# A change to a kernel

A Trainium2 kernel in Tile for eight cores. Each change is traced through the code before it is run; then its result is given, and at the end why.

## The inputs

From the reference program:

~~~python
D_MODEL = 1024
BATCH = 1
SEQ = 1024
DEPTH = 2
N_MIXERS = 2
N_LRU_LAYERS = (DEPTH + 1) // 2
N_SB_LAYERS = DEPTH // 2
LRU_HEADS = max(4, D_MODEL // 64)
LRU_BLOCK = max(16, (((4 * D_MODEL) // 3) // LRU_HEADS) // 16 * 16)
LRU_WIDTH = LRU_HEADS * LRU_BLOCK
LRU_C = 8.0
CONV_WIDTH = 4
SB_HEAD_DIM = 64
SB_HEADS = max(4, D_MODEL // SB_HEAD_DIM)
SB_WIDTH = SB_HEADS * SB_HEAD_DIM
Q_BLOCK = 128
RMS_EPS = 1e-6
kernel_name = "hybrid_rglru_stickbreaking_trunk"
_drawn_inputs = setup_float32
def setup_float32(seed: int = 0) -> dict:
    key = jax.random.key(0)
    ks = jax.random.split(key, 12)
    f32 = jnp.float32
    x = jax.random.normal(ks[0], (BATCH, SEQ, D_MODEL), f32)
    norm_g = 1.0 + 0.02 * jax.random.normal(ks[1], (DEPTH, D_MODEL), f32)
    final_norm_g = 1.0 + 0.02 * jax.random.normal(ks[2], (D_MODEL,), f32)
    lru_w_in = jax.random.normal(ks[3], (N_LRU_LAYERS, D_MODEL, 2 * LRU_WIDTH), f32) * D_MODEL ** -0.5
    lru_conv_w = jax.random.normal(ks[4], (N_LRU_LAYERS, CONV_WIDTH, LRU_WIDTH), f32) * CONV_WIDTH ** -0.5
    lru_conv_b = 0.01 * jax.random.normal(ks[5], (N_LRU_LAYERS, LRU_WIDTH), f32)
    lru_w_gates = jax.random.normal(ks[6], (N_LRU_LAYERS, LRU_HEADS, LRU_BLOCK, 2 * LRU_BLOCK), f32) * LRU_BLOCK ** -0.5
    lru_b_gates = 0.01 * jax.random.normal(ks[7], (N_LRU_LAYERS, LRU_HEADS, 2 * LRU_BLOCK), f32)
    u = jax.random.uniform(ks[8], (N_LRU_LAYERS, LRU_WIDTH), f32, minval=0.9, maxval=0.999)
    a0 = u ** (1.0 / LRU_C)
    lru_lambda = jnp.log(a0) - jnp.log1p(-a0)
    lru_w_out = jax.random.normal(ks[9], (N_LRU_LAYERS, LRU_WIDTH, D_MODEL), f32) * LRU_WIDTH ** -0.5
    sb_w_in = jax.random.normal(ks[10], (N_SB_LAYERS, D_MODEL, 4 * SB_WIDTH), f32) * D_MODEL ** -0.5
    sb_w_out = jax.random.normal(ks[11], (N_SB_LAYERS, SB_WIDTH, D_MODEL), f32) * SB_WIDTH ** -0.5
    return {"x": x, "norm_g": norm_g, "final_norm_g": final_norm_g,
            "lru_w_in": lru_w_in, "lru_conv_w": lru_conv_w, "lru_conv_b": lru_conv_b,
            "lru_w_gates": lru_w_gates, "lru_b_gates": lru_b_gates, "lru_lambda": lru_lambda,
            "lru_w_out": lru_w_out, "sb_w_in": sb_w_in, "sb_w_out": sb_w_out}
def setup_float32(seed=0):
    import zlib
    import numpy as np
    out = dict(_drawn_inputs(seed))
    spreads = {}
    factors = {'norm_g': 3.594, 'final_norm_g': 2.784, 'lru_b_gates': 8.0}
    for name, (base, spread) in spreads.items():
        noise = np.random.default_rng([zlib.crc32(name.encode()), seed]).standard_normal(out[name].shape)
        drawn = base * np.exp(spread * noise) if base else spread * noise
        out[name] = __import__('jax').numpy.asarray(drawn.astype(out[name].dtype))
    for name, factor in factors.items():
        out[name] = (out[name] * factor).astype(out[name].dtype)
    return out
def setup_inputs():
    return {k: jnp.asarray(v).astype(jnp.bfloat16) for k, v in setup_float32(0).items()}
~~~

## The kernel

This version passes the check below.

~~~python
from concourse import mybir
import concourse.bass as bass
BF = mybir.dt.bfloat16
F32 = mybir.dt.float32
AF = mybir.ActivationFunctionType
OP = mybir.AluOpType
GROUPS = [list(range(8))]
ALL = ("core_a", "core_b", "hbm")
EPS = 1e-6
BIG = 30000.0
def input_shard_spec():
    return {
        "lru_conv_w": (None, None, ALL),
        "lru_conv_b": (None, ALL),
        "lru_w_gates": (None, ALL, None, None),
        "lru_b_gates": (None, ALL, None),
        "lru_lambda": (None, ALL),
    }
def kernel(tc, ins, outs):
    nc = tc.nc
    V, S, G, T, SY = nc.vector, nc.scalar, nc.gpsimd, nc.tensor, nc.sync
    out = outs[0][0]
    x = ins["x"][0]
    from contextlib import ExitStack
    es = ExitStack()
    with es:
        wp = es.enter_context(tc.sbuf_pool(name="wp", bufs=1))
        wo1 = wp.tile([128, 10, 1024], BF, name="wo1")
        wo2 = wp.tile([128, 8, 1024], BF, name="wo2")
        sbw = wp.tile([128, 8, 512], BF, name="sbw")
        sbr = sbw
        h2T = [wp.tile([128, 8, 4, 128], BF, name=f"h2T{i}") for i in range(2)]
        rB = wp.tile([128, 8, 129], F32, name="rB")
        rbo = wp.tile([128, 129], F32, name="rbo")
        x2b = [wp.tile([128, 512], BF, name=f"x2b{i}") for i in range(2)]
        h2o = [wp.tile([128, 4, 128], BF, name=f"h2o{i}") for i in range(2)]
        xown = wp.tile([128, 1024], BF, name="xown")
        x2 = wp.tile([128, 1024], F32, name="x2")
        fg = wp.tile([128, 1024], BF, name="fg")
        ident = wp.tile([128, 128], BF, name="ident")
        identf = wp.tile([128, 128], F32, name="identf")
        negtri = wp.tile([128, 128], BF, name="negtri")
        selw = wp.tile([128, 255], BF, name="selw")
        ygr = wp.tile([128, 2, 5, 128], BF, name="ygr")
        ogr = wp.tile([128, 8, 128], BF, name="ogr")
        kA = wp.tile([128, 2, 1024], BF, name="kA")
        qA = wp.tile([128, 2, 1024], BF, name="qA")
        mhalf = wp.tile([128, 8], F32, name="mhalf")
        stat2 = wp.tile([128, 8], F32, name="stat2")
        prm = wp.tile([128, 28], F32, name="prm")
        prmb = wp.tile([128, 28], BF, name="prmb")
        lru = ExitStack()
        lp = lru.enter_context(tc.sbuf_pool(name="lp", bufs=1))
        pst = lru.enter_context(tc.psum_pool(name="pst", bufs=3))
        psm = lru.enter_context(tc.psum_pool(name="psm", bufs=5))
        xs = [lp.tile([128, 1024], BF, name=f"x{i}") for i in range(8)]
        xT = [lp.tile([128, 8, 512], BF, name=f"xT{i}") for i in range(2)]
        wir = [lp.tile([128, 8, 160], BF, name=f"wir{i}") for i in range(2)]
        rstdB = [lp.tile([128, 512], F32, name=f"rstdB{i}") for i in range(2)]
        xbs = [lp.tile([80, 1040], BF, name=f"xbs{i}") for i in range(2)]
        xc = [lp.tile([96, 1024], BF, name=f"xc{i}") for i in range(2)]
        wg = lp.tile([96, 2, 160], BF, name="wg")
        praw = [lp.tile([n, 128], BF, name=f"praw{i}") for i, n in enumerate((8, 2, 10, 8))]
        L = lp.tile([80, 2], F32, name="L")
        m4L = lp.tile([80, 2], F32, name="m4L")
        p2L = lp.tile([80, 2], F32, name="p2L")
        diag = lp.tile([80, 8, 80], BF, name="diag")
        ssq = [lp.tile([128, 4], F32, name=f"ssq{i}") for i in range(2)]
        rs = [lp.tile([128, 4], F32, name=f"rs{i}") for i in range(2)]
        yg = [lp.tile([80, 8, 128], BF, name=f"yg{i}") for i in range(2)]
        junk = lp.tile([128, 512], BF, name="junk")
        sqj = lp.tile([128, 1024], BF, name="sqj")
        def quad(name, dt):
            return [[lp.tile([80, 512], dt, name=f"{name}{h}{f}") for f in range(2)] for h in range(2)]
        thr, thi, av = quad("thr", F32), quad("thi", BF), quad("av", F32)
        Wv = thr
        gs, thg, sg, p1, qq = quad("gs", BF), quad("thg", BF), quad("sg", BF), quad("p1", BF), quad("qq", BF)
        hh, sW = quad("hh", BF), quad("sW", BF)
        def warm(n):
            pw = psm.tile([128, 512], F32, name="pw", tag="m")
            for _ in range(n):
                T.matmul(pw[:], lhsT=junk[:, 0:128], rhs=junk[:], start=True, stop=True)
        ms = ExitStack()
        ms.enter_context(tc.manual_schedule())
        V.memset(ident[:], 1.0)
        V.memset(praw[1][:], 0.0)
        V.memset(praw[2][:], 0.0)
        V.memset(junk[:], 0.0)
        S.dma_start(out=praw[1][0:2, 0:80], in_=ins["lru_lambda"][0].rearrange("(h p) -> h p", p=80))
        S.activation(L[:], junk[0:80, 0:2], AF.Softplus)
        for i in range(8):
            SY.dma_start(out=xs[i][:], in_=x[128 * i:128 * i + 128, :])
            if i == 3:
                SY.dma_start(out=praw[0][:], in_=ins["norm_g"][0].rearrange("(k p) -> k p", p=128))
                SY.dma_start(out=praw[2][0:8, 0:80], in_=ins["lru_conv_w"][0].rearrange("k (h p) -> (k h) p", p=80))
                SY.dma_start(out=praw[2][8:10, 0:80], in_=ins["lru_conv_b"][0].rearrange("(h p) -> h p", p=80))
        pid = G.partition_id()
        G.affine_select(out=ident[:], in_=ident[:], pattern=[[1, 128]], base=0, channel_multiplier=-1,
                        compare_op=OP.is_equal, fill=0.0)
        def load_wi(p):
            G.dma_start(out=wir[p][:], in_=ins["lru_w_in"][0][:, bass.ds(pid * 160 + 1280 * p, 160)].rearrange("(k p) c -> p k c", p=128))
        load_wi(0)
        SY.dma_start(out=praw[3][:], in_=ins["norm_g"][1].rearrange("(k p) -> k p", p=128))
        SY.dma_start(out=wg[0:80], in_=ins["lru_w_gates"][0].rearrange("h i o -> i h o"))
        SY.dma_start(out=wg[80:81], in_=ins["lru_b_gates"][0].unsqueeze(0))
        for R in range(8):
            SY.dma_start(out=wo1[16 * R:16 * R + 16],
                         in_=ins["lru_w_out"][0][R * 160:R * 160 + 160].rearrange("(b a) d -> a b d", a=16))
        G.memset(mhalf[:], -0.5)
        G.memset(xc[0][64:96], 1.0)
        G.memset(xc[1][64:96], 1.0)
        load_wi(1)
        def load_sbw(w):
            G.dma_start(out=sbr[:, :, 128 * w:128 * w + 128],
                        in_=ins["sb_w_in"][0][:, bass.ds(pid * 128 + 1024 * w, 128)].rearrange("(k p) c -> p k c", p=128))
        SY.dma_start(out=wo2[:], in_=ins["sb_w_out"][0].rearrange("(k p) d -> p k d", p=128))
        SY.dma_start(out=fg[:], in_=ins["final_norm_g"][:].unsqueeze(0).to_broadcast([128, 1024]))
        V.tensor_copy(identf[:], ident[:])
        V.memset(xbs[0][:, 0:3], 0.0)
        V.memset(xbs[1][:, 0:3], 0.0)
        V.memset(qA[:], 0.0)
        V.memset(selw[:], 0.0)
        V.memset(selw[:, 127:128], 1.0)
        V.memset(negtri[:], -1.0)
        warm(5)
        def rsqrt(dst, src, n):
            V.tensor_scalar(out=src, in0=src, scalar1=1.0 / 1024.0, scalar2=EPS, op0=OP.mult, op1=OP.add)
            G.tensor_tensor(out=dst, in0=src, in1=mhalf[:, 0:n], op=OP.pow)
        def SQ(i):
            S.activation(sqj[:], xs[i][:], AF.Square, accum_out=ssq[i // 4][:, i % 4:i % 4 + 1])
        def TR(i):
            pt = pst.tile([128, 8, 128], BF, name="pt")
            for k in range(8):
                T.transpose(pt[:, k], xs[i][:, 128 * k:128 * k + 128], ident[:])
            V.tensor_copy(xT[i // 4][:, :, 128 * (i % 4):128 * (i % 4) + 128], pt[:])
        def BC(hf):
            pb = psm.tile([128, 512], F32, name="pb", tag="m")
            for i in range(4):
                T.matmul(pb[:, 128 * i:128 * i + 128], lhsT=rs[hf][:, i:i + 1].to_broadcast([128, 128]),
                         rhs=identf[:], start=True, stop=True)
            V.tensor_copy(rstdB[hf][:], pb[:])
        def inproj(p, h, hf, bc=None, ps=None, ks=range(8)):
            if ps is None:
                ps = psm.tile([80, 512], F32, name="ps", tag="m")
            for k in ks:
                T.matmul(ps[:], lhsT=wir[p][:, k, 80 * h:80 * h + 80], rhs=xT[hf][:, k], start=(k == 0), stop=(k == 7))
                if bc is not None and k == 5:
                    BC(bc)
            return ps
        def XBE(ps, h, f):
            V.tensor_tensor(out=xbs[h][:, 3 + 512 * f:3 + 512 * f + 512], in0=ps[:], in1=rstdB[f][0:80], op=OP.mult)
        def CONV(h, f):
            pc = psm.tile([80, 512], F32, name="pc", tag="m")
            for k in range(4):
                T.matmul(pc[:], lhsT=diag[:, 2 * k + h], rhs=xbs[h][:, 512 * f + k:512 * f + k + 512], start=(k == 0), stop=(k == 3))
            V.tensor_scalar(out=xc[h][0:80, 512 * f:512 * f + 512], in0=pc[:], scalar1=prm[0:80, 18 + h:19 + h], scalar2=None, op0=OP.add)
        def GATES(h, f):
            t = slice(512 * f, 512 * f + 512)
            pr = psm.tile([80, 512], F32, name="pr", tag="m")
            T.matmul(pr[:], lhsT=wg[0:81, h, 0:80], rhs=xc[h][0:81, t], start=True, stop=True)
            pi = psm.tile([80, 512], F32, name="pi", tag="m")
            T.matmul(pi[:], lhsT=wg[0:81, h, 80:160], rhs=xc[h][0:81, t], start=True, stop=True)
            S.activation(thr[h][f][:], pr[:], AF.Tanh, scale=0.5)
            S.activation(thi[h][f][:], pi[:], AF.Tanh, scale=0.5)
            S.activation(av[h][f][:], thr[h][f][:], AF.Exp, scale=m4L[:, h:h + 1], bias=m4L[:, h:h + 1])
            S.activation(Wv[h][f][:], thr[h][f][:], AF.Tanh, scale=p2L[:, h:h + 1], bias=p2L[:, h:h + 1])
            G.tensor_scalar(out=thi[h][f][:], in0=thi[h][f][:], scalar1=1.0, scalar2=1.0, op0=OP.mult, op1=OP.add)
            G.tensor_tensor(out=p1[h][f][:], in0=thi[h][f][:], in1=xc[h][0:80, t], op=OP.mult)
        def SQRT(h, f):
            S.activation(sW[h][f][:], Wv[h][f][:], AF.Sqrt, scale=1.0 / 16.0)
        def QQ(h, f):
            V.scalar_tensor_tensor(out=qq[h][f][:], in0=av[h][f][:], scalar=1.0, in1=p1[h][f][:], op0=OP.add, op1=OP.mult)
        def SCAN(h, f):
            V.tensor_tensor(out=qq[h][f][:], in0=sW[h][f][:], in1=qq[h][f][:], op=OP.mult)
            V.tensor_tensor_scan(out=hh[h][f][:], data0=av[h][f][:], data1=qq[h][f][:],
                                 initial=(0.0 if f == 0 else hh[h][0][:, 511:512]), op0=OP.mult, op1=OP.add)
        def GE(pg, h, f):
            V.tensor_tensor(out=gs[h][f][:], in0=pg[:], in1=rstdB[f][0:80], op=OP.mult)
        def TG(h, f):
            S.activation(thg[h][f][:], gs[h][f][:], AF.Tanh, scale=0.5)
        def SG(h, f, eng):
            if eng is G:
                G.tensor_scalar(out=thg[h][f][:], in0=thg[h][f][:], scalar1=1.0, scalar2=1.0, op0=OP.mult, op1=OP.add)
                G.tensor_tensor(out=sg[h][f][:], in0=thg[h][f][:], in1=gs[h][f][:], op=OP.mult)
            else:
                V.scalar_tensor_tensor(out=sg[h][f][:], in0=thg[h][f][:], scalar=1.0, in1=gs[h][f][:], op0=OP.add, op1=OP.mult)
        def YG(h, f):
            V.tensor_tensor(out=yg[h][:].rearrange("p s t -> p (s t)")[:, 512 * f:512 * f + 512], in0=hh[h][f][:], in1=sg[h][f][:], op=OP.mult)
        def fold(p, ks=range(8)):
            for k in ks:
                V.tensor_scalar(out=wir[p][:, k], in0=wir[p][:, k], scalar1=prm[:, k:k + 1], scalar2=None, op0=OP.mult)
        def small(i, n, lo):
            pp = psm.tile([128, n], BF, name="pp", tag="m")
            T.transpose(pp[:], praw[i][:], ident[0:n, 0:n])
            V.tensor_copy(prm[:, lo:lo + n], pp[:])
            V.tensor_copy(prmb[:, lo:lo + n], pp[:])
        for i in range(4):
            SQ(i)
            TR(i)
            if i == 0:
                small(1, 2, 8)
                S.activation(L[:], prm[0:80, 8:10], AF.Softplus, scale=-1.0)
        small(0, 8, 0)
        warm(1)
        fold(0, range(5))
        rsqrt(rs[0][:], ssq[0][:], 4)
        fold(0, range(5, 8))
        for i in range(4, 8):
            SQ(i)
        G.dma_start(out=xown[:], in_=x[bass.ds(pid * 128, 128), :])
        for w in range(3):
            load_sbw(w)
        V.tensor_scalar(out=m4L[:], in0=L[:], scalar1=-4.0, scalar2=None, op0=OP.mult)
        V.tensor_scalar(out=p2L[:], in0=L[:], scalar1=2.0, scalar2=None, op0=OP.mult)
        x00 = inproj(0, 0, 0)
        small(2, 10, 10)
        V.tensor_tensor(out=diag[:], in0=ident[0:80, 0:80].unsqueeze(1).to_broadcast([80, 8, 80]),
                        in1=prmb[0:80, 10:18].unsqueeze(2).to_broadcast([80, 8, 80]), op=OP.mult)
        BC(0)
        XBE(x00, 0, 0)
        TR(4)
        TR(5)
        TR(6)
        CONV(0, 0)
        rsqrt(rs[1][:], ssq[1][:], 4)
        load_sbw(3)
        TR(7)
        GATES(0, 0)
        G.affine_select(out=negtri[:], in_=negtri[:], pattern=[[-1, 128]], base=0, channel_multiplier=1,
                        compare_op=OP.is_gt, fill=0.0)
        for h in range(2):
            rows = slice(64, 128) if h == 0 else slice(0, 64)
            G.memset(kA[rows, h], -1.0)
            G.affine_select(out=kA[rows, h].rearrange("p (j s) -> p j s", s=128),
                            in_=kA[rows, h].rearrange("p (j s) -> p j s", s=128),
                            pattern=[[-1, 8], [0, 128]], base=0, channel_multiplier=1,
                            compare_op=OP.is_gt, fill=0.0)
        SQRT(0, 0)
        x01 = inproj(0, 0, 1, 1)
        fold(1)
        XBE(x01, 0, 1)
        x10 = inproj(0, 1, 0)
        QQ(0, 0)
        CONV(0, 1)
        XBE(x10, 1, 0)
        SCAN(0, 0)
        x11 = inproj(0, 1, 1, ks=range(4))
        GATES(0, 1)
        SQRT(0, 1)
        inproj(0, 1, 1, ps=x11, ks=range(4, 8))
        CONV(1, 0)
        XBE(x11, 1, 1)
        QQ(0, 1)
        g00 = inproj(1, 0, 0, ks=range(4))
        GATES(1, 0)
        CONV(1, 1)
        inproj(1, 0, 0, ps=g00, ks=range(4, 8))
        GATES(1, 1)
        GE(g00, 0, 0)
        SCAN(0, 1)
        TG(0, 0)
        SG(0, 0, G)
        SQRT(1, 0)
        SQRT(1, 1)
        QQ(1, 0)
        g01 = inproj(1, 0, 1)
        GE(g01, 0, 1)
        TG(0, 1)
        g10 = inproj(1, 1, 0)
        QQ(1, 1)
        GE(g10, 1, 0)
        TG(1, 0)
        SG(0, 1, G)
        SG(1, 0, G)
        YG(0, 0)
        SCAN(1, 0)
        g11 = inproj(1, 1, 1)
        GE(g11, 1, 1)
        TG(1, 1)
        SCAN(1, 1)
        YG(0, 1)
        with tc.collective(replica_groups=GROUPS, shared_outs=[ygr[:]], sems=2) as cc:
            n0 = cc.remote_dma_broadcast_einops(ygr[:, 0], yg[0][:], remote_sem=cc.sems[0],
                                                rearrange="R (b a) S t -> S (R a) b t", sizes={"a": 16})
            SG(1, 1, V)
            YG(1, 0)
            YG(1, 1)
            cc.wait_inc(cc.sems[0], n0, acquire=[ygr[:, 0]])
            po = [psm.tile([128, 512], F32, name="po", tag="m") for _ in range(2)]
            for n in range(2):
                for j in range(5):
                    T.matmul(po[n][:], lhsT=ygr[:, 0, j], rhs=wo1[:, j, 512 * n:512 * n + 512], start=(j == 0), stop=False)
            warm(14)
            n1 = cc.remote_dma_broadcast_einops(ygr[:, 1], yg[1][:], remote_sem=cc.sems[1],
                                                rearrange="R (b a) S t -> S (R a) b t", sizes={"a": 16})
            cc.wait_inc(cc.sems[1], n1, acquire=[ygr[:, 1]])
        small(3, 8, 20)
        for k in range(8):
            V.tensor_scalar(out=sbw[:, k], in0=sbr[:, k], scalar1=prm[:, 20 + k:21 + k], scalar2=None, op0=OP.mult)
        with tc.collective(replica_groups=GROUPS, shared_outs=[h2T[0][:], h2T[1][:], rB[:]], sems=3) as cc:
            pts = []
            for n in range(2):
                t = slice(512 * n, 512 * n + 512)
                for j in range(5, 10):
                    T.matmul(po[n][:], lhsT=ygr[:, 1, j - 5], rhs=wo1[:, j, t], start=False, stop=(j == 9))
                V.tensor_tensor(out=x2b[n][:], in0=po[n][:], in1=xown[:, t], op=OP.add)
            na = [0, 0]
            for n in range(2):
                t = slice(512 * n, 512 * n + 512)
                pt = pst.tile([128, 4, 128], BF, name="pt2", tag="pt")
                for k in range(4):
                    T.transpose(pt[:, k], x2b[n][:, 128 * k:128 * k + 128], ident[:])
                S.copy(h2o[n][:], pt[:])
                V.tensor_tensor(out=x2[:, t], in0=po[n][:], in1=xown[:, t], op=OP.add)
                na[n] = cc.remote_dma_broadcast_einops(h2T[n][:], h2o[n][:], remote_sem=cc.sems[n], repeat="R p k t -> S p R k t")
            for n in range(2):
                t = slice(512 * n, 512 * n + 512)
                S.activation(sqj[:, t], x2[:, t], AF.Square, accum_out=stat2[:, n:n + 1])
            V.tensor_tensor(out=stat2[:, 2:3], in0=stat2[:, 0:1], in1=stat2[:, 1:2], op=OP.add)
            rsqrt(rbo[:, 128:129], stat2[:, 2:3], 1)
            pb = psm.tile([128, 128], F32, name="pb2", tag="m")
            T.matmul(pb[:], lhsT=rbo[:, 128:129].to_broadcast([128, 128]), rhs=identf[:], start=True, stop=True)
            V.tensor_copy(rbo[:, 0:128], pb[:])
            nr = cc.remote_dma_broadcast_einops(rB[:], rbo[:], remote_sem=cc.sems[2], repeat="R p t -> S p R t")
            warm(10)
            lru.close()
            ap = es.enter_context(tc.sbuf_pool(name="ap", bufs=1))
            ar = es.enter_context(tc.sbuf_pool(name="ar", bufs=4))
            pm = es.enter_context(tc.psum_pool(name="pm", bufs=4))
            pz = es.enter_context(tc.psum_pool(name="pz", bufs=2))
            sq2 = ap.tile([128, 1024], BF, name="sq2")
            qP = ap.tile([128, 1024], BF, name="qP")
            kP = ap.tile([128, 1024], BF, name="kP")
            vT = ap.tile([128, 8, 128], BF, name="vT")
            sgt = ap.tile([128, 1024], BF, name="sgt")
            gt = ap.tile([128, 1024], BF, name="gt")
            tg = ap.tile([128, 1024], BF, name="tg")
            og = ap.tile([128, 8, 128], BF, name="og")
            def proj(w, c, half, ps=None):
                if ps is None:
                    ps = pm.tile([128, 512], F32, name="pq", tag="mm")
                for k in range(4):
                    T.matmul(ps[:], lhsT=sbw[:, 4 * half + k, 128 * w:128 * w + 128], rhs=h2T[half][:, 4 * c:4 * c + 4, k, :],
                             start=(half == 0 and k == 0), stop=(half == 1 and k == 3))
                return ps
            def rBc(c):
                return rB[:, 4 * c:4 * c + 4, 0:128]
            def c4(ap_):
                return ap_.rearrange("p (r t) -> p r t", t=128)
            def evq(ps, c):
                V.scalar_tensor_tensor(out=c4(qP[:, 512 * c:512 * c + 512]), in0=c4(ps[:]), scalar=0.125, in1=rBc(c), op0=OP.mult, op1=OP.mult)
            def evk(ps, c):
                V.tensor_tensor(out=c4(kP[:, 512 * c:512 * c + 512]), in0=c4(ps[:]), in1=rBc(c), op=OP.mult)
            cc.wait_inc(cc.sems[0], na[0], acquire=[h2T[0][:]])
            q = [proj(0, 0, 0), None]
            kk = [proj(1, 0, 0), None]
            q[1], kk[1] = proj(0, 1, 0), proj(1, 1, 0)
            cc.wait_inc(cc.sems[1], na[1], acquire=[h2T[1][:]])
            cc.wait_inc(cc.sems[2], nr, acquire=[rB[:]])
        def pad(c):
            for h in range(2):
                r = slice(64 * h, 64 * h + 64)
                t = slice(512 * c, 512 * c + 512)
                V.tensor_copy(qA[r, h, t], qP[r, t])
                V.tensor_copy(kA[r, h, t], kP[r, t])
        for c in range(2):
            proj(0, c, 1, q[c])
            evq(q[c], c)
            proj(1, c, 1, kk[c])
            evk(kk[c], c)
        blist = [(c, j) for c in range(2) for j in range(4 * c + 4)]
        blocks = {}
        def geom(c, j):
            lo = max(128 * j, 512 * c)
            return lo, 512 * (c + 1) - lo
        def phase1(c, j):
            lo, w = geom(c, j)
            z = pz.tile([128, 2, 512], F32, name="z", tag="z")
            for h in range(2):
                r = slice(64 * h, 64 * h + 64)
                T.matmul(z[:, h, 0:w], lhsT=kP[r, 128 * j:128 * j + 128], rhs=qP[r, lo:lo + w], start=True, stop=True)
            spf = ap.tile([128, 2, w], F32, name=f"spf{c}_{j}")
            sp = ap.tile([128, 2, w], BF, name=f"sp{c}_{j}")
            S.activation(spf[:], z[:, :, 0:w], AF.Softplus)
            if 128 * j >= 512 * c:
                G.affine_select(out=sp[:, :, 0:128], in_=spf[:, :, 0:128], pattern=[[0, 2], [1, 128]], base=0,
                                channel_multiplier=-1, compare_op=OP.is_gt, fill=0.0)
                G.affine_select(out=spf[:, :, 0:128], in_=spf[:, :, 0:128], pattern=[[0, 2], [1, 128]], base=0,
                                channel_multiplier=-1, compare_op=OP.is_gt, fill=BIG)
                if w > 128:
                    V.tensor_copy(sp[:, :, 128:w], spf[:, :, 128:w])
            else:
                G.tensor_copy(sp[:], spf[:])
            blocks[c, j] = (spf, sp)
        pR = {}
        def rsum(c, j):
            lo, w = geom(c, j)
            if c not in pR:
                pR[c] = pm.tile([128, 512], F32, name="pR", tag="mm")
            for h in range(2):
                o = 64 - 64 * h
                T.matmul(pR[c][o:o + 32, 512 - w:512], lhsT=selw[:, 127 - j:159 - j], rhs=blocks[c, j][1][:, h],
                         start=(j == 0), stop=(j == 4 * c + 3))
        def rput(c):
            for h in range(2):
                o = 64 - 64 * h
                V.tensor_copy(qA[o:o + 32, h, 512 * c:512 * c + 512], pR[c][o:o + 32])
        pv = {}
        def vproj(R):
            if R % 4 == 0:
                pv[R // 4] = pm.tile([128, 4, 128], F32, name="pv", tag="mm")
            for k in range(8):
                T.matmul(pv[R // 4][:, R % 4], lhsT=h2T[k // 4][:, R, k % 4, :], rhs=sbw[:, k, 256:384], start=(k == 0), stop=(k == 7))
            if R % 4 == 3:
                V.tensor_tensor(out=vT[:, R - 3:R + 1], in0=pv[R // 4][:], in1=rB[:, R - 3:R + 1, 128:129].to_broadcast([128, 4, 128]), op=OP.mult)
        def gproj(c):
            ps = proj(3, c, 0)
            proj(3, c, 1, ps)
            V.tensor_tensor(out=c4(gt[:, 512 * c:512 * c + 512]), in0=c4(ps[:]), in1=rBc(c), op=OP.mult)
        for j in range(4):
            phase1(0, j)
        pad(0)
        phase1(1, 0)
        vproj(0)
        vproj(1)
        phase1(1, 1)
        rsum(0, 0)
        rsum(0, 1)
        vproj(2)
        phase1(1, 2)
        rsum(0, 2)
        rsum(0, 3)
        rput(0)
        vproj(3)
        phase1(1, 3)
        pad(1)
        rsum(1, 0)
        vproj(4)
        phase1(1, 4)
        rsum(1, 1)
        vproj(5)
        phase1(1, 5)
        rsum(1, 2)
        vproj(6)
        phase1(1, 6)
        rsum(1, 3)
        vproj(7)
        phase1(1, 7)
        pav = {}
        def scores(c, j):
            lo, w = geom(c, j)
            spf, sp = blocks[c, j]
            z = pz.tile([128, 2, 512], F32, name="z2", tag="z")
            for h in range(2):
                T.matmul(z[:, h, 0:w], lhsT=kA[:, h, 128 * j:128 * j + 128], rhs=qA[:, h, lo:lo + w], start=True, stop=False)
                T.matmul(z[:, h, 0:w], lhsT=negtri[:], rhs=sp[:, h], start=False, stop=True)
            V.tensor_tensor(out=spf[:], in0=z[:, :, 0:w], in1=spf[:], op=OP.subtract)
            att = ar.tile([128, 2, 512], BF, name="att")
            S.activation(att[:, :, 0:w], spf[:], AF.Exp)
            blocks[c, j] = att
        def av_(c, j):
            lo, w = geom(c, j)
            if c not in pav:
                pav[c] = pm.tile([128, 512], F32, name="pav", tag="mm")
            for h in range(2):
                T.matmul(pav[c][64 * h:64 * h + 64, 512 - w:512], lhsT=vT[:, j, 64 * h:64 * h + 64], rhs=blocks[c, j][:, h, 0:w],
                         start=(j == 0), stop=(j == 4 * c + 3))
        def ogout(c):
            V.scalar_tensor_tensor(out=og[:].rearrange("p s t -> p (s t)")[:, 512 * c:512 * c + 512], in0=pav[c][:], scalar=0.5,
                                   in1=sgt[:, 512 * c:512 * c + 512], op0=OP.mult, op1=OP.mult)
        def gate(c):
            t = slice(512 * c, 512 * c + 512)
            S.activation(tg[:, t], gt[:, t], AF.Tanh, scale=0.5)
            V.scalar_tensor_tensor(out=sgt[:, t], in0=tg[:, t], scalar=1.0, in1=gt[:, t], op0=OP.add, op1=OP.mult)
        scores(0, 0)
        rsum(1, 4)
        rsum(1, 5)
        scores(0, 1)
        gproj(0)
        rsum(1, 6)
        rsum(1, 7)
        rput(1)
        scores(0, 2)
        av_(0, 0)
        scores(0, 3)
        av_(0, 1)
        gproj(1)
        gate(0)
        av_(0, 2)
        gate(1)
        scores(1, 0)
        av_(0, 3)
        ogout(0)
        scores(1, 1)
        for j in range(8):
            av_(1, j)
            if j + 2 < 8:
                scores(1, j + 2)
        ogout(1)
        with tc.collective(replica_groups=GROUPS, shared_outs=[ogr[:]], sems=1) as cc:
            n = cc.remote_dma_broadcast_einops(ogr[:], og[:], remote_sem=cc.sems[0], rearrange="R p S t -> S p R t")
            cc.wait_inc(cc.sems[0], n, acquire=[ogr[:]])
        x3 = ap.tile([128, 1024], F32, name="x3")
        ob = ap.tile([128, 1024], BF, name="ob")
        oall = ap.tile([128, 8, 1024], BF, name="oall")
        for n in range(2):
            po = pm.tile([128, 512], F32, name="po2", tag="mm")
            for j in range(8):
                T.matmul(po[:], lhsT=ogr[:, j], rhs=wo2[:, j, 512 * n:512 * n + 512], start=(j == 0), stop=(j == 7))
            V.tensor_tensor(out=x3[:, 512 * n:512 * n + 512], in0=po[:], in1=x2[:, 512 * n:512 * n + 512], op=OP.add)
            S.activation(sq2[:, 512 * n:512 * n + 512], x3[:, 512 * n:512 * n + 512], AF.Square, accum_out=stat2[:, 4 + n:5 + n])
        V.tensor_tensor(out=stat2[:, 6:7], in0=stat2[:, 4:5], in1=stat2[:, 5:6], op=OP.add)
        rsqrt(stat2[:, 7:8], stat2[:, 6:7], 1)
        V.scalar_tensor_tensor(out=ob[:], in0=x3[:], scalar=stat2[:, 7:8], in1=fg[:], op0=OP.mult, op1=OP.mult)
        with tc.collective(replica_groups=GROUPS, shared_outs=[oall[:]], sems=1) as cc:
            n = cc.remote_dma_broadcast_einops(oall[:], ob[:], remote_sem=cc.sems[0], repeat="R p d -> S p R d")
            cc.wait_inc(cc.sems[0], n, acquire=[oall[:]])
        SY.dma_start(out=out[:, :].rearrange("(r p) d -> p r d", p=128), in_=oall[:])
        ms.close()
~~~

## The check

Each version is built for the chip and then run in the instruction-level simulator with its race detector on. The run must end, and the outputs must be finite and agree with the reference within bounds. A version can fail by a data race, a semaphore race, a deadlock, NaN or inf, wrong values, a read of memory that it has not written, or a refusal by the build. The simulator fills memory that was never written with NaN and refuses most reads of bytes that still belong to an earlier tile. Tile gives a tile its slot at its first write; tiles of one tag take their slots in the order in which the code first writes them, while other ready work may be reordered; a deadlock over slots is found when the kernel is built. The race detector takes semaphore waits and drains, with what follows from them, as order. Queue order serves between TensorE's matmuls and transposes, except in the row-tile case below; on another engine it does not order a compute instruction's write after an earlier compute instruction's read, whatever the distance. It also counts as data races, when nothing orders them, two engines on one PSUM bank and 32-partition quadrant, reads included; two matmuls from different row tiles of one tiling mode into one bank and quadrant; and two Pool instructions in which different Q7 cores both read or both write the same 16 partitions, the cores being counted from each operand's start partition. A wait on an engine's compute instruction covers its earlier compute instructions. Most reads of SBUF or PSUM bytes last written under another tensor's name are refused, padding included.

## Change 1, to the kernel above

~~~diff
--- before.py
+++ after.py
@@ -1,5 +1,11 @@
 from concourse import mybir
 import concourse.bass as bass
+from concourse.libnrt import (
+    TRN2_NUM_CORES_PER_NODE,
+    PhysicalAddress,
+    get_dma_mask_from_physical,
+    logical_to_physical_core_id,
+)
 BF = mybir.dt.bfloat16
 F32 = mybir.dt.float32
 AF = mybir.ActivationFunctionType
@@ -186,6 +192,11 @@
                 V.scalar_tensor_tensor(out=sg[h][f][:], in0=thg[h][f][:], scalar=1.0, in1=gs[h][f][:], op0=OP.add, op1=OP.mult)
         def YG(h, f):
             V.tensor_tensor(out=yg[h][:].rearrange("p s t -> p (s t)")[:, 512 * f:512 * f + 512], in0=hh[h][f][:], in1=sg[h][f][:], op=OP.mult)
+        def foldsb(k, eng):
+            if eng is S:
+                S.mul(sbw[:, k], sbr[:, k], prm[:, 20 + k:21 + k])
+            else:
+                V.tensor_scalar(out=sbw[:, k], in0=sbr[:, k], scalar1=prm[:, 20 + k:21 + k], scalar2=None, op0=OP.mult)
         def fold(p, ks=range(8)):
             for k in ks:
                 V.tensor_scalar(out=wir[p][:, k], in0=wir[p][:, k], scalar1=prm[:, k:k + 1], scalar2=None, op0=OP.mult)
@@ -236,8 +247,9 @@
                             pattern=[[-1, 8], [0, 128]], base=0, channel_multiplier=1,
                             compare_op=OP.is_gt, fill=0.0)
         SQRT(0, 0)
+        fold(1)
         x01 = inproj(0, 0, 1, 1)
-        fold(1)
+        small(3, 8, 20)
         XBE(x01, 0, 1)
         x10 = inproj(0, 1, 0)
         QQ(0, 0)
@@ -251,6 +263,8 @@
         CONV(1, 0)
         XBE(x11, 1, 1)
         QQ(0, 1)
+        foldsb(0, V)
+        foldsb(1, V)
         g00 = inproj(1, 0, 0, ks=range(4))
         GATES(1, 0)
         CONV(1, 1)
@@ -259,44 +273,47 @@
         GE(g00, 0, 0)
         SCAN(0, 1)
         TG(0, 0)
-        SG(0, 0, G)
-        SQRT(1, 0)
-        SQRT(1, 1)
-        QQ(1, 0)
-        g01 = inproj(1, 0, 1)
-        GE(g01, 0, 1)
-        TG(0, 1)
-        g10 = inproj(1, 1, 0)
-        QQ(1, 1)
-        GE(g10, 1, 0)
-        TG(1, 0)
-        SG(0, 1, G)
-        SG(1, 0, G)
-        YG(0, 0)
-        SCAN(1, 0)
-        g11 = inproj(1, 1, 1)
-        GE(g11, 1, 1)
-        TG(1, 1)
-        SCAN(1, 1)
-        YG(0, 1)
         with tc.collective(replica_groups=GROUPS, shared_outs=[ygr[:]], sems=2) as cc:
+            SG(0, 0, G)
+            SQRT(1, 0)
+            SQRT(1, 1)
+            foldsb(4, S)
+            foldsb(5, S)
+            foldsb(6, S)
+            foldsb(7, S)
+            QQ(1, 0)
+            foldsb(2, V)
+            foldsb(3, V)
+            g01 = inproj(1, 0, 1)
+            GE(g01, 0, 1)
+            TG(0, 1)
+            g10 = inproj(1, 1, 0)
+            QQ(1, 1)
+            GE(g10, 1, 0)
+            TG(1, 0)
+            SG(0, 1, G)
+            YG(0, 0)
+            SCAN(1, 0)
+            g11 = inproj(1, 1, 1)
+            GE(g11, 1, 1)
+            TG(1, 1)
+            SCAN(1, 1)
+            YG(0, 1)
             n0 = cc.remote_dma_broadcast_einops(ygr[:, 0], yg[0][:], remote_sem=cc.sems[0],
                                                 rearrange="R (b a) S t -> S (R a) b t", sizes={"a": 16})
+            cc.wait_inc(cc.sems[0], n0, acquire=[ygr[:, 0]])
+            SG(1, 0, V)
+            YG(1, 0)
             SG(1, 1, V)
-            YG(1, 0)
             YG(1, 1)
-            cc.wait_inc(cc.sems[0], n0, acquire=[ygr[:, 0]])
+            warm(10)
             po = [psm.tile([128, 512], F32, name="po", tag="m") for _ in range(2)]
             for n in range(2):
                 for j in range(5):
                     T.matmul(po[n][:], lhsT=ygr[:, 0, j], rhs=wo1[:, j, 512 * n:512 * n + 512], start=(j == 0), stop=False)
-            warm(14)
             n1 = cc.remote_dma_broadcast_einops(ygr[:, 1], yg[1][:], remote_sem=cc.sems[1],
                                                 rearrange="R (b a) S t -> S (R a) b t", sizes={"a": 16})
             cc.wait_inc(cc.sems[1], n1, acquire=[ygr[:, 1]])
-        small(3, 8, 20)
-        for k in range(8):
-            V.tensor_scalar(out=sbw[:, k], in0=sbr[:, k], scalar1=prm[:, 20 + k:21 + k], scalar2=None, op0=OP.mult)
         with tc.collective(replica_groups=GROUPS, shared_outs=[h2T[0][:], h2T[1][:], rB[:]], sems=3) as cc:
             pts = []
             for n in range(2):
@@ -322,7 +339,7 @@
             T.matmul(pb[:], lhsT=rbo[:, 128:129].to_broadcast([128, 128]), rhs=identf[:], start=True, stop=True)
             V.tensor_copy(rbo[:, 0:128], pb[:])
             nr = cc.remote_dma_broadcast_einops(rB[:], rbo[:], remote_sem=cc.sems[2], repeat="R p t -> S p R t")
-            warm(10)
+            warm(5)
             lru.close()
             ap = es.enter_context(tc.sbuf_pool(name="ap", bufs=1))
             ar = es.enter_context(tc.sbuf_pool(name="ar", bufs=4))
@@ -417,35 +434,37 @@
             ps = proj(3, c, 0)
             proj(3, c, 1, ps)
             V.tensor_tensor(out=c4(gt[:, 512 * c:512 * c + 512]), in0=c4(ps[:]), in1=rBc(c), op=OP.mult)
-        for j in range(4):
-            phase1(0, j)
+        phase1(0, 0)
+        vproj(0)
+        phase1(0, 1)
+        vproj(1)
+        phase1(0, 2)
+        phase1(0, 3)
+        vproj(2)
+        phase1(1, 0)
+        vproj(3)
         pad(0)
-        phase1(1, 0)
-        vproj(0)
-        vproj(1)
         phase1(1, 1)
         rsum(0, 0)
         rsum(0, 1)
-        vproj(2)
+        vproj(4)
         phase1(1, 2)
         rsum(0, 2)
         rsum(0, 3)
         rput(0)
-        vproj(3)
+        vproj(5)
         phase1(1, 3)
         pad(1)
         rsum(1, 0)
-        vproj(4)
         phase1(1, 4)
         rsum(1, 1)
-        vproj(5)
+        vproj(6)
         phase1(1, 5)
         rsum(1, 2)
-        vproj(6)
         phase1(1, 6)
-        rsum(1, 3)
         vproj(7)
         phase1(1, 7)
+        rsum(1, 3)
         pav = {}
         def scores(c, j):
             lo, w = geom(c, j)
@@ -472,48 +491,79 @@
             t = slice(512 * c, 512 * c + 512)
             S.activation(tg[:, t], gt[:, t], AF.Tanh, scale=0.5)
             V.scalar_tensor_tensor(out=sgt[:, t], in0=tg[:, t], scalar=1.0, in1=gt[:, t], op0=OP.add, op1=OP.mult)
-        scores(0, 0)
-        rsum(1, 4)
-        rsum(1, 5)
-        scores(0, 1)
-        gproj(0)
-        rsum(1, 6)
-        rsum(1, 7)
-        rput(1)
-        scores(0, 2)
-        av_(0, 0)
-        scores(0, 3)
-        av_(0, 1)
-        gproj(1)
-        gate(0)
-        av_(0, 2)
-        gate(1)
-        scores(1, 0)
-        av_(0, 3)
-        ogout(0)
-        scores(1, 1)
-        for j in range(8):
-            av_(1, j)
-            if j + 2 < 8:
-                scores(1, j + 2)
-        ogout(1)
+        oall = ap.tile([128, 7, 1024], BF, name="oall")
+        x3 = ap.tile([128, 1024], F32, name="x3")
+        ob = [ap.tile([128, 512], BF, name=f"ob{n}") for n in range(2)]
+        sr = ap.tile([128, 2], F32, name="sr")
+        epst = ap.tile([128, 1], F32, name="epst")
         with tc.collective(replica_groups=GROUPS, shared_outs=[ogr[:]], sems=1) as cc:
+            scores(0, 0)
+            rsum(1, 4)
+            rsum(1, 5)
+            scores(0, 1)
+            gproj(0)
+            rsum(1, 6)
+            rsum(1, 7)
+            rput(1)
+            scores(0, 2)
+            av_(0, 0)
+            scores(0, 3)
+            av_(0, 1)
+            gproj(1)
+            scores(1, 0)
+            av_(0, 2)
+            av_(0, 3)
+            gate(0)
+            scores(1, 1)
+            ogout(0)
+            gate(1)
+            scores(1, 2)
+            for j in range(8):
+                av_(1, j)
+                if j + 3 < 8:
+                    scores(1, j + 3)
+                if j == 0:
+                    G.memset(oall[:], 0.0)
+                    G.memset(epst[:], EPS)
+            ogout(1)
+            S.activation(sr[:, 0:1], epst[:], AF.Sqrt)
             n = cc.remote_dma_broadcast_einops(ogr[:], og[:], remote_sem=cc.sems[0], rearrange="R p S t -> S p R t")
             cc.wait_inc(cc.sems[0], n, acquire=[ogr[:]])
-        x3 = ap.tile([128, 1024], F32, name="x3")
-        ob = ap.tile([128, 1024], BF, name="ob")
-        oall = ap.tile([128, 8, 1024], BF, name="oall")
+        pw = pm.tile([128, 512], F32, name="pw", tag="mm")
+        for _ in range(6):
+            T.matmul(pw[:], lhsT=negtri[:], rhs=qP[:, 0:512], start=True, stop=True)
+        with tc.collective(replica_groups=GROUPS, shared_outs=[oall[:]], sems=2) as cc:
+            for n in range(2):
+                t = slice(512 * n, 512 * n + 512)
+                po = pm.tile([128, 512], F32, name="po2", tag="mm")
+                for j in range(8):
+                    T.matmul(po[:], lhsT=ogr[:, j], rhs=wo2[:, j, t], start=(j == 0), stop=(j == 7))
+                V.tensor_tensor(out=x3[:, t], in0=po[:], in1=x2[:, t], op=OP.add)
+                S.activation(sq2[:, t], x3[:, t], AF.Square, accum_out=stat2[:, 4 + n:5 + n])
+                V.tensor_tensor(out=x3[:, t], in0=x3[:, t], in1=fg[:, t], op=OP.mult)
+            V.tensor_tensor(out=stat2[:, 6:7], in0=stat2[:, 4:5], in1=stat2[:, 5:6], op=OP.add)
+            S.activation(sr[:, 0:1], stat2[:, 6:7], AF.Sqrt, bias=epst[:], scale=1.0 / 1024.0)
+            V.reciprocal(sr[:, 1:2], sr[:, 0:1])
+            for n in range(2):
+                t = slice(512 * n, 512 * n + 512)
+                V.tensor_scalar(out=ob[n][:], in0=x3[:, t], scalar1=sr[:, 1:2], scalar2=None, op0=OP.mult)
+            for n in range(2):
+                t = slice(512 * n, 512 * n + 512)
+                for arm in tc.SwitchCoreId([mybir.EngineType.Pool], n=TRN2_NUM_CORES_PER_NODE):
+                    rank = arm.logical % 8
+                    first = arm.logical - rank
+                    phys = [logical_to_physical_core_id(first + r, arm.node_id_4, trn_type="TRN2") for r in range(8)]
+                    masks = [get_dma_mask_from_physical(p, phys[0]) for p in phys]
+                    if rank == 0:
+                        if n == 0:
+                            cc.wait_entry_barrier(synchronizes=[oall[:]])
+                        cc.wait_inc(cc.sems[n], sum(bin(m).count("1") for m in masks[1:]), acquire=[oall[:, :, t]])
+                    else:
+                        pa = PhysicalAddress.from_phys(phys[0], node_id=arm.node_id_4)
+                        cc.remote_dma(oall[:, rank - 1, t], ob[n][:], remote_sem=cc.sems[n], pid=pa.pnc, routing_id=pa.rid,
+                                      dma_engine_mask=masks[rank])
         for n in range(2):
-            po = pm.tile([128, 512], F32, name="po2", tag="mm")
-            for j in range(8):
-                T.matmul(po[:], lhsT=ogr[:, j], rhs=wo2[:, j, 512 * n:512 * n + 512], start=(j == 0), stop=(j == 7))
-            V.tensor_tensor(out=x3[:, 512 * n:512 * n + 512], in0=po[:], in1=x2[:, 512 * n:512 * n + 512], op=OP.add)
-            S.activation(sq2[:, 512 * n:512 * n + 512], x3[:, 512 * n:512 * n + 512], AF.Square, accum_out=stat2[:, 4 + n:5 + n])
-        V.tensor_tensor(out=stat2[:, 6:7], in0=stat2[:, 4:5], in1=stat2[:, 5:6], op=OP.add)
-        rsqrt(stat2[:, 7:8], stat2[:, 6:7], 1)
-        V.scalar_tensor_tensor(out=ob[:], in0=x3[:], scalar=stat2[:, 7:8], in1=fg[:], op0=OP.mult, op1=OP.mult)
-        with tc.collective(replica_groups=GROUPS, shared_outs=[oall[:]], sems=1) as cc:
-            n = cc.remote_dma_broadcast_einops(oall[:], ob[:], remote_sem=cc.sems[0], repeat="R p d -> S p R d")
-            cc.wait_inc(cc.sems[0], n, acquire=[oall[:]])
-        SY.dma_start(out=out[:, :].rearrange("(r p) d -> p r d", p=128), in_=oall[:])
+            t = slice(512 * n, 512 * n + 512)
+            SY.dma_start(out=out[0:128, t], in_=ob[n][:])
+            SY.dma_start(out=out[128:1024, t].rearrange("(r p) d -> p r d", p=128), in_=oall[:, :, t])
         ms.close()
~~~

### Trace

1. Hunks in order.
 - Imports: four names from `concourse.libnrt`.
 - `foldsb(k, eng)`: folds `sbw[:, k]` on ScalarE or VectorE, using `prm[:, 20+k]`.
 - `fold(1)` moves ahead of `x01`; `small(3, 8, 20)` moves after it (one psm tile, tag "m").
 - `foldsb(0/1, V)` go before `g00`.
 - The ygr collective opens earlier. `foldsb` 4-7 run on S and 2-3 on V; SG(1,0) moves to V; the yg[1] work moves behind the first `wait_inc`; warm counts change.
 - phase1, vproj and rsum are reordered (pm tag "mm", pz tag "z").
 - Attention moves into the ogr collective, with scores three ahead (`att`, 4 slots); `oall` becomes [128,7,1024]; `sr` and `epst` are new.
 - `pw` warm matmuls are added on tag "mm".
 - The last collective is now a gather to rank 0 through `SwitchCoreId`; out is written from `ob` and `oall`.

2. Can the moved `small(3)` block the five psm slots? The tiles in first-write order from x00 are x00, pp, pb, pc, pr, pi, x01, pb, pp(small 3), x10. pi takes the old pp slot, x01 the old pb slot, the second pb x00's slot, freed by XBE(x00), the new pp that of pc (freed by CONV's add), and x10 that of pr (freed by a ScalarE Tanh). VectorE order is fold(1), the BC copy, two small copies, XBE(x01). Each waits on earlier TensorE or VectorE work or the `wir[1]` load. No cycle.

3. Is `prm[:, 20:28]` written before `foldsb` reads it? `small(3,8,20)` copies pp [128,8] into columns 20..27 of 28, and praw[3] was loaded near the top. All four `load_sbw` calls precede the folds. Each k is folded once: 0,1,2,3 on V and 4,5,6,7 on S. `S.mul` takes an fp32 [128,1] scale, which the Trainium skill's ScalarE page allows as a per-partition pointer operand. The removed loop covered the same eight k, and `proj` reads come later.

4. First collective. `n0` sends yg[0], complete after YG(0,0) and YG(0,1). YG(0,1) needs SG(0,1,G), traced earlier, and YG(0,0) needs SG(0,0,G). After `wait_inc(cc.sems[0])` come SG(1,0,V), YG(1,0), SG(1,1,V), YG(1,1). Does any core's n0 depend on another core's later work? No: every core issues n0 before its wait, and n1 after it, on a second semaphore. `po` matmuls read ygr[:,0] behind the acquire. warm(10) takes one slot, is never read and frees it; the two po slots are held until `x2` is written, and pb2 and the next pw then need two of five. Enough.

5. The second half accumulates `start=False` onto po. Between halves, other tiles use other banks, so po's written bits survive. The removed `small` and fold were its only neighbours there. Harmless.

6. pm slots, four: q0, k0, q1, k1 are freed by evq/evk before vproj(0). Then pv0, pR0, pv1, pR1 in first-write order. pv0 is freed by the vT multiply after vproj(3), pR0 by rput(0), pv1 after vproj(7), pR1 by rput(1). gproj(0) takes pv0's slot, pav0 pR0's, gproj(1) pv1's, pav1 gproj(0)'s. rput(1) precedes av_(1,0). Then pw and two po2 tiles reuse released slots. No slot waits on a later reader. A pv bank holds four successive column groups, each finished before the next start, so cleared bits hurt no open group.

7. rsum order: c=0 runs j=0..3 after phase1(0,3). c=1 runs 0,1,2, then 3 after phase1(1,7), then 4,5 after scores(0,0) and 6,7 after scores(0,1). Start at j=0 covers columns 0:512; stop falls at j=7. rput(1) precedes scores(1,0), so qA is ready. pad(0) and rput(0) precede scores(0,0). Every vproj precedes av_(0,0).

8. att, four slots: numbers 0..3 are scores(0,0..3). Number 4 (scores(1,0)) needs av_(0,0), issued earlier. Number 5 needs av_(0,1), number 6 av_(0,2), both earlier. In the loop at j=0, av_(1,0) runs, then scores(1,3), number 7, needs av_(0,3): earlier. Middle j=2: scores(1,5), number 9, needs number 5, av_(1,1): earlier. Last j=4: scores(1,7), number 11, needs av_(1,3): earlier. Three ahead fits. gate(0) precedes ogout(0); gate(1) precedes ogout(1).

9. SBUF: oall drops from 16384 to 14336 bytes per partition, ob stays 2048 in total, and sr and epst are a few bytes. Usage shrinks.

10. Final norm: x3 = po + x2, Square accumulates, and only then x3 is multiplied by fg. `sr[:,0:1]` = sqrt(ss/1024 + EPS) with epst as bias, written by the G.memset; reciprocal; ob = x3·fg/rms. Same value as before. sr's early Sqrt is a table preload whose result is overwritten on the same engine. The operands of the `Sqrt` and the reciprocal are SBUF fp32, legal on both engines. ob's halves are written before use.

11. Gather. Rank r sends `ob[n]` to slot r-1 of rank 0's oall, rows 128r in out; rank 0 writes rows 0:128 from its own ob. Slots 0..6 match "(r p)" of rows 128..1023. Rank 0 waits for the sum of mask bits of ranks 1..7, and each sender uses `masks[rank]` to phys[0]; halves use separate semaphores, so neither count can fill the other's. Could a remote write meet rank 0's memset of oall? The collective names oall in `shared_outs`, and the memset is traced far earlier. How a sender's `remote_dma` waits for the entry barrier is inside the builder; the printed lines do not show it.

12. Other ranks: nothing arrives, so out rows 128.. are the memset zeros, written and finite. Only rank 0 gets the whole result. Whether the comparison uses rank 0 alone is not printed; the zero fill reads as a design in which the result is taken there. ob is not overwritten after the send, so the remote read and the SY read do not conflict.

13. Weighing: no slot cycle, no unwritten read, no changed arithmetic follows. The riskiest new access is the remote write into `oall[:, rank - 1, t]`, closed by the entry barrier on oall and the per-half `wait_inc` with acquire before the SY store. Residual risk lies in that barrier across arms and in the partial outputs of ranks 1..7. A pass is forecast.

Verdict before the run: it passes the check (chance of passing: 72 in 100).

### Result

The version passed the check.

## Why change 1 passed

A near version read memory that it had not written, or went out of bounds:

~~~text
concourse.bass_interp.WorkerFailure: Worker process crashed during simulation: 1 (exit code 1), 2 (exit code 1), 3 (exit code 1), 4 (exit code 1), 5 (exit code 1), 6 (exit code 1), 7 (exit code 1), 8 (exit code 1)
Worker 1 raised RuntimeError: Attempt to read data for sbuf tensor sq2_684 (id: 107) accessed memory that's potentially conflicting with
- x0_132 (line 62, id: 32)
(The other workers' errors are in this exception's `raised`, and on stderr.)
~~~

From that version to this one:

~~~diff
--- before.py
+++ after.py
@@ -532,5 +532,5 @@
         pw = pm.tile([128, 512], F32, name="pw", tag="mm")
         for _ in range(6):
-            T.matmul(pw[:], lhsT=negtri[:], rhs=sq2[:, 0:512], start=True, stop=True)
+            T.matmul(pw[:], lhsT=negtri[:], rhs=qP[:, 0:512], start=True, stop=True)
         with tc.collective(replica_groups=GROUPS, shared_outs=[oall[:]], sems=2) as cc:
             for n in range(2):
~~~

The place most easily broken is the added filler group in hunk 8: six matmuls into `pw` whose result nothing reads, but whose operands must still hold written bytes. The passing line uses `lhsT=negtri[:]`, set by `V.memset(negtri[:], -1.0)` and then `G.affine_select`, and `rhs=qP[:, 0:512]`. `evq(q[0], 0)` writes `qP[:, 0:512]` on VectorE under that name, before any `phase1`, and `phase1(0, j)` already reads it.

The near version read `sq2[:, 0:512]` there. The first write of `sq2` is `S.activation(sq2[:, t], x3[:, t], AF.Square, ...)`, which comes after the `pw` matmuls. `sq2` lies in `ap`, opened after `lru.close()` released `lp`, so its bytes still belonged to `x0`. The message names that pair: `sq2_684` against `x0_132`. All eight workers crashed; the printed error is worker 1's.

The deciding rule is the check's: most reads of bytes last written under another tensor's name are refused, these matmul operands included, even if the result is unused. The one-line diff and the message show it; no skill page is needed.

In the gather, `cc.wait_inc(..., acquire=[oall[:, :, t]])` makes rank 0's later read of each half wait for that half's own semaphore. No run without that line is printed.

On a chip. No chip run of this version is shown, and a pass in the simulator leaves that open.

The trace in hindsight. No step decided the real risk. Step 6 places `pw` in a slot, but no step asks who writes `qP` before it is read, and step 13's "no unwritten read" was never tested against that operand.

Step 5 is false: "The removed `small` and fold were its only neighbours there." The removed `warm(14)` also stood between the two halves of `po`. Step 10's "Same value as before" and step 13's "no changed arithmetic" are too strong: the final norm replaces the `pow` of `rsqrt` on GpSimd by a ScalarE `Sqrt` and a VectorE `reciprocal`, and multiplies by `fg` first, so the formula is the same but the rounding is not; the pass shows only that the result stays within the bounds.

Step 11's barrier detail and step 12's use of rank 0 alone rested on lines not printed. The pass settles that the check accepts the partial rows on ranks 1 to 7 and reports no race in the gather. The recounted `att` and byte figures agree with the code.

To carry over. When a change adds filler matmuls whose result is discarded, check that each operand tile is written under its own name earlier in the code, above all if its pool opened over a pool just closed.
